# A change to a kernel

A Trainium2 kernel in Tile for eight cores. Each change is traced through the code before it is run; then its result is given, and at the end why.

## The inputs

From the reference program:

~~~python
D_MODEL = 1024
BATCH = 1
SEQ = 512
DEPTH = 2
N_MIXERS = 2
SSM_GROUP = 16
SSM_GROUPS = D_MODEL // SSM_GROUP
SSM_STATE = 64
CONV_WIDTH = 3
FFN_HIDDEN = ((8 * D_MODEL + 3 * 256 - 1) // (3 * 256)) * 256
N_SSM_LAYERS = (DEPTH + 1) // 2
N_CONV_LAYERS = DEPTH // 2
RMS_EPS = 1e-6
DT_MIN = 1e-3
DT_MAX = 1e-1
kernel_name = "hybrid_s5_shortconv_adaln"
~~~

The reference program's inputs, by name, type and shape, before any split over the cores:

~~~text
x: bfloat16 [1, 512, 1024]
c: bfloat16 [1, 1024]
norm1_g: bfloat16 [2, 1024]
norm2_g: bfloat16 [2, 1024]
w_ada: bfloat16 [2, 1024, 6144]
b_ada: bfloat16 [2, 6144]
ssm_a_re: bfloat16 [1, 64, 64]
ssm_a_im: bfloat16 [1, 64, 64]
ssm_log_step: bfloat16 [1, 64]
ssm_b_re: bfloat16 [1, 64, 64, 16]
ssm_b_im: bfloat16 [1, 64, 64, 16]
ssm_c_re: bfloat16 [1, 64, 16, 64]
ssm_c_im: bfloat16 [1, 64, 16, 64]
ssm_d: bfloat16 [1, 1024]
ssm_w_out: bfloat16 [1, 1024, 2048]
conv_w_in: bfloat16 [1, 1024, 3072]
conv_w: bfloat16 [1, 3, 1024]
conv_w_out: bfloat16 [1, 1024, 1024]
w_ffn_in: bfloat16 [2, 1024, 5632]
w_ffn_out: bfloat16 [2, 2816, 1024]
final_g: bfloat16 [1024]
~~~

## The kernel

This version passes the check below.

~~~python
from contextlib import ExitStack
import concourse.bass as bass
from concourse import mybir
F32 = mybir.dt.float32
BF16 = mybir.dt.bfloat16
AF = mybir.ActivationFunctionType
ALU = mybir.AluOpType
D = 1024
L = 512
H = 2
TH = L // H
FS = 352
FT = (128, 128, 96)
T = 8
NC = L // T
CH = NC // H
MAGIC = 12582912.0
TWO_PI = 6.283185307179586
C1 = 6.28125
C2 = 0.0019350051879882812
C3 = TWO_PI - C1 - C2
EPS = 1e-6
def input_shard_spec():
    c = ("core_a", "core_b", "hbm")
    return {
        "conv_w_out": (None, None, c),
        "w_ffn_out": (None, None, c),
        "ssm_a_re": (None, c, None),
        "ssm_a_im": (None, c, None),
        "ssm_log_step": (None, c),
        "ssm_b_re": (None, c, None, None),
        "ssm_b_im": (None, c, None, None),
        "ssm_c_re": (None, c, None, None),
        "ssm_c_im": (None, c, None, None),
        "ssm_d": (None, c),
        "conv_w": (None, None, c),
        "norm1_g": (None, c),
        "norm2_g": (None, c),
        "final_g": (c,),
    }
def kernel(tc, ins, outs):
    nc = tc.nc
    out = outs[0]
    v, s, g, te, sy = nc.vector, nc.scalar, nc.gpsimd, nc.tensor, nc.sync
    with (
        tc.sbuf_pool(name="const", bufs=1) as cp,
        tc.sbuf_pool(name="wts", bufs=1) as wp,
        tc.sbuf_pool(name="xch", bufs=1) as xp,
        tc.psum_pool(name="ps", bufs=8) as pp,
        ExitStack() as stack,
        tc.manual_schedule(),
    ):
        ep_cm = tc.sbuf_pool(name="early", bufs=1)
        ep = ep_cm.__enter__()
        def psum(shape, dt=F32, name="ps"):
            return pp.tile(shape, dt, name=name, tag="ps")
        ident_f = cp.tile([128, 128], F32, name="ident_f")
        ident = cp.tile([128, 128], BF16, name="ident")
        ones_f = cp.tile([128, 128], F32, name="ones_f")
        ones_b = cp.tile([128, 1], BF16, name="ones_b")
        mhalf = cp.tile([128, 4], F32, name="mhalf")
        mult = cp.tile([128, 74], F32, name="mult")
        BS = ep.tile([128, 2, 9, 4, 2, 16], BF16, name="BS")
        CC = ep.tile([128, 2, 9, 4, 2, 16], BF16, name="CC")
        KB = ep.tile([128, 8, 128], BF16, name="KB")
        U32 = mybir.dt.uint32
        v.memset(ones_f[:], 1.0)
        g.affine_select(out=ident_f[:], in_=ones_f[:], pattern=[[1, 128]], compare_op=ALU.is_equal,
                        fill=0.0, base=0, channel_multiplier=-1)
        g.iota(mult[:, 0:9], pattern=[[1, 9]], base=0, channel_multiplier=0, allow_small_or_imprecise_dtypes=True)
        g.iota(mult[:, 10:74], pattern=[[8, 64]], base=0, channel_multiplier=0, allow_small_or_imprecise_dtypes=True)
        v.memset(mult[:, 9:10], 0.5)
        v.memset(ones_b[:], 1.0)
        pair_f = cp.tile([2, 128], F32, name="pair_f")
        pair = cp.tile([2, 128], BF16, name="pair")
        g.affine_select(out=pair_f[:], in_=ones_f[0:2, :], pattern=[[1, 128]], compare_op=ALU.is_ge,
                        fill=0.0, base=0, channel_multiplier=-64)
        g.affine_select(out=pair[:], in_=pair_f[:], pattern=[[-1, 128]], compare_op=ALU.is_ge,
                        fill=0.0, base=63, channel_multiplier=64)
        magic_c = cp.tile([128, 2], F32, name="magic_c")
        v.memset(magic_c[:, 0:1], MAGIC)
        v.memset(magic_c[:, 1:2], -MAGIC)
        g.memset(CC[:].rearrange("p a b c d e -> p (a b c d e)").bitcast(U32), 0)
        v.memset(mhalf[:], -0.5)
        eps_c = cp.tile([128, 1], F32, name="eps_c")
        v.memset(eps_c[:], EPS)
        v.memset(BS[:].rearrange("p a b c d e -> p (a b c d e)").bitcast(U32), 0)
        v.tensor_copy(out=ident[:], in_=ident_f[:])
        ls24 = cp.tile([2, 4], BF16, name="ls24")
        s.dma_start(out=ls24[:], in_=ins["ssm_log_step"][0].rearrange("(q e) -> e q", e=2))
        warm = cp.tile([128, 1], F32, name="warm")
        s.activation(out=warm[:], in_=ones_f[:, 0:1], func=AF.Exp)
        rowsC = cp.tile([8, 128], BF16, name="rowsC")
        rowsA = cp.tile([14, 128], BF16, name="rowsA")
        rowsD = cp.tile([7, 128], BF16, name="rowsD")
        colS = cp.tile([128, 2, 4], BF16, name="colS")
        xo = wp.tile([128, 4, 128], BF16, name="xo")
        Bri = cp.tile([128, 2, 4, 16], BF16, name="Bri")
        Cin = ep.tile([128, 2, 64], BF16, name="Cin")
        xv = ins["x"][0].rearrange("(t p) d -> p t d", p=128)
        wada = wp.tile([128, 6, 8, 128], BF16, name="wada")
        wada1 = wp.tile([128, 8, 768], BF16, name="wada1")
        adav = ins["w_ada"].rearrange("l (k p) (m c) -> p l m k c", p=128, m=6)
        adav1 = ins["w_ada"][1].rearrange("(k p) n -> p k n", p=128)
        def load_ada(m, after=False):
            if after:
                g.memset(wada[:, m, 0, 0:1], 0.0)
            sy.dma_start(out=wada[:, m], in_=adav[:, 0, m, :, bass.ds(own, 128)])
        def load_ada1():
            for k in (0, 4):
                sy.dma_start(out=wada1[:, k : k + 4, :], in_=adav1[:, k : k + 4, bass.ds(pid * 768, 768)])
        sy.dma_start(out=colS[:, 1, :], in_=ins["ssm_a_im"][0].rearrange("(q e) p -> (e p) q", e=2))
        sy.dma_start(out=colS[:, 0, :], in_=ins["ssm_a_re"][0].rearrange("(q e) p -> (e p) q", e=2))
        s.dma_start(out=rowsC[:], in_=ins["c"].rearrange("o (k p) -> (o k) p", p=128))
        sy.dma_start(out=Bri[:, 0], in_=ins["ssm_b_re"][0].rearrange("(q e) p h -> (e p) q h", e=2))
        s.dma_start(out=Bri[:, 1], in_=ins["ssm_b_im"][0].rearrange("(q e) p h -> (e p) q h", e=2))
        wglu = wp.tile([128, 8, 2, 128], BF16, name="wglu")
        wfi = [wp.tile([128, 8, 2, FS], BF16, name="wfi0"), None]
        wfo = [wp.tile([128, 8, 3, 128], BF16, name="wfo0"), None]
        def load_fo(l, kt, after=False, eng=sy):
            r = FT[kt]
            if after:
                g.memset(wfo[l][0:r, 0, kt, 0:1], 0.0)
            ov = ins["w_ffn_out"][l].rearrange("(r f) c -> f r c", r=8)
            eng.dma_start(out=wfo[l][0:r, :, kt, :], in_=ov[kt * 128 : kt * 128 + r])
        load_fo(0, 0, eng=s)
        pid = sy.partition_id()
        own = pid * 128
        sy.dma_start(out=xo[:], in_=xv[:, :, bass.ds(own, 128)])
        load_ada(0)
        load_ada(1)
        for r, nm in enumerate(("ssm_c_re", "ssm_c_im")):
            g.dma_start(out=Cin[:, r, :], in_=ins[nm][0].rearrange("g h p -> (g h) p"))
        pid_g = g.partition_id()
        g.dma_start(
            out=rowsA[0:6, :],
            in_=ins["b_ada"][0].rearrange("(m c) -> m c", m=6)[:, bass.ds(pid_g * 128, 128)],
        )
        g.dma_start(out=rowsA[6:8, :], in_=ins["norm1_g"][:, :])
        g.dma_start(out=rowsA[8:14, :], in_=ins["b_ada"][1].rearrange("(b c) -> b c", c=128)[bass.ds(pid_g * 6, 6), :])
        g.dma_start(out=rowsD[0:2, :], in_=ins["norm2_g"][:, :])
        g.dma_start(out=rowsD[2:3, :], in_=ins["ssm_d"][:, :])
        g.dma_start(out=rowsD[3:6, :], in_=ins["conv_w"][0])
        g.dma_start(out=rowsD[6:7, :], in_=ins["final_g"].rearrange("(o c) -> o c", o=1))
        gv = ins["ssm_w_out"][0].rearrange("(k p) (m c) -> p k m c", p=128, m=2)
        wci = wp.tile([128, 8, 3, 128], BF16, name="wci")
        wco = wp.tile([128, 8, 128], BF16, name="wco")
        def load_fi(l, m, after=False, ks=(0, 4)):
            fv = ins["w_ffn_in"][l].rearrange("(k p) (m c) -> p k m c", p=128, m=2)
            for k in ks:
                if after:
                    g.memset(wfi[l][:, k, m, 0:1], 0.0)
                sy.dma_start(out=wfi[l][:, k : k + 4, m, :], in_=fv[:, k : k + 4, m, bass.ds(pid * FS, FS)])
        cvv = ins["conv_w_in"][0].rearrange("(k p) (m c) -> p k m c", p=128, m=3)
        def load_ci(m):
            g.memset(wci[:, 0, m, 0:1], 0.0)
            sy.dma_start(out=wci[:, :, m, :], in_=cvv[:, :, m, bass.ds(own, 128)])
        def load_co():
            g.memset(wco[:, 0, 0:1], 0.0)
            sy.dma_start(out=wco[:], in_=ins["conv_w_out"][0].rearrange("(k p) c -> p k c", p=128))
        src, dst, names = {}, {}, []
        def xbuf(n, ss, ds_, dt, share=None, ssrc=None):
            names.append(n)
            src[n] = ssrc if ssrc is not None else xp.tile(ss, dt, name=f"s_{n}")
            dst[n] = dst[share] if share else xp.tile(ds_, dt, name=f"d_{n}")
        xbuf("s0", [128, 4], [128, 8, 4], F32)
        xbuf("md0", [128, 1], [128, 8, 1], F32)
        xbuf("md1", [128, 6], [128, 8, 6], F32)
        for h in range(H):
            for n, sh in (("y", None), ("x1", None), ("x2", None), ("cv", "y"), ("x3", "x1")):
                xbuf(f"{n}{h}", [128, TH], [128, 8, TH], BF16, share=sh and f"{sh}{h}")
            for i in range(1, 4):
                xbuf(f"s{i}{h}", [128, 2], [128, 8, 2], F32)
            for l in range(2):
                for i in range(3):
                    xbuf(f"a{l}{i}{h}", [FT[i], TH], [FT[i], 8, TH], BF16, share=f"a0{i}{h}" if l else None)
            xbuf(f"sf{h}", [128, 2], [128, 8, 2], F32)
            xbuf(f"fin{h}", [128, 256], [128, 8, 256], BF16)
        uniq = list({id(t): t for t in dst.values()}.values())
        with tc.collective(replica_groups=[list(range(8))], sems=len(names),
                           shared_outs=[t[:] for t in uniq]) as cc:
            sem = dict(zip(names, cc.sems))
            def send(n):
                inc = cc.remote_dma_broadcast_einops(dst[n][:], src[n][:], remote_sem=sem[n], repeat="R p f -> S p R f")
                cc.wait_inc(sem[n], inc, acquire=[dst[n][:]])
            def t4(name, shape=(128, 4), dt=F32):
                return cp.tile(list(shape), dt, name=name)
            psB = psum([128, 4])
            te.matmul(psB[:], lhsT=pair[:], rhs=ls24[:], start=True, stop=True)
            dt = t4("dt")
            s.activation(out=dt[:], in_=psB[:], func=AF.Exp)
            lri = t4("lri", (128, 3, 4))
            v.tensor_scalar_mul(out=lri[:, 1], in0=colS[:, 1], scalar1=1.0 / TWO_PI)
            v.tensor_copy(out=lri[:, 2], in_=colS[:, 1])
            v.tensor_scalar_min(out=lri[:, 0], in0=colS[:, 0], scalar1=-1e-4)
            psC = psum([128, 8], BF16)
            te.transpose(psC[:], rowsC[:], ident[0:8, 0:8])
            tc8, hc8 = t4("tc8", (128, 8)), t4("hc8", (128, 8))
            cact = t4("cact", (128, 8), BF16)
            sqd, den, lrid = t4("sqd", (128, 3, 4)), t4("den"), t4("lrid", (128, 2, 4))
            xt = t4("xt", (128, 2, 4))
            v.tensor_tensor(out=sqd[:], in0=lri[:], in1=lri[:], op=ALU.mult)
            v.tensor_tensor(out=xt[:], in0=lri[:, 0:2], in1=dt[:].unsqueeze(1).to_broadcast([128, 2, 4]), op=ALU.mult)
            v.tensor_tensor(out=den[:], in0=sqd[:, 0], in1=sqd[:, 2], op=ALU.add)
            xx, th = xt[:, 0], xt[:, 1]
            kk, rn = t4("kk"), t4("rn")
            v.tensor_scalar_add(out=kk[:], in0=th, scalar1=MAGIC)
            v.reciprocal(out=den[:], in_=den[:])
            v.scalar_tensor_tensor(out=rn[:], in0=kk[:], scalar=-MAGIC, in1=th, op0=ALU.add, op1=ALU.subtract)
            earg = t4("earg", (128, 4, 9))
            v.tensor_tensor(out=earg[:], in0=mult[:, 0:9].unsqueeze(1).to_broadcast([128, 4, 9]),
                            in1=xx.unsqueeze(2).to_broadcast([128, 4, 9]), op=ALU.mult)
            tnh, mag = t4("tnh"), t4("mag", (128, 4, 9))
            s.activation(out=tnh[:], in_=xx, func=AF.Tanh, scale=0.5)
            s.activation(out=mag[:], in_=earg[:], func=AF.Exp)
            s.activation(out=tc8[:], in_=psC[:], func=AF.Tanh, scale=0.5)
            s.activation(out=hc8[:], in_=psC[:], func=AF.Copy, scale=0.5)
            ang = ep.tile([128, 2, 4, 10], F32, name="ang")
            rnd = ep.tile([128, 2, 4, 10], F32, name="rnd")
            ang2 = ep.tile([128, 4, 64], F32, name="ang2")
            rnd2 = ep.tile([128, 4, 64], F32, name="rnd2")
            WB, Bb = t4("WB", (128, 2, 4, 16)), t4("Bb", (128, 2, 4, 16))
            m1, m2 = t4("m1", (128, 2, 4, 16)), t4("m2", (128, 2, 4, 16))
            om, am0, ss = t4("om"), t4("am0"), t4("ss")
            def qb(a):
                return a.unsqueeze(1).unsqueeze(3).to_broadcast([128, 2, 4, 16])
            v.tensor_tensor(out=ang[:, 0], in0=mult[:, 0:10].unsqueeze(1).to_broadcast([128, 4, 10]),
                            in1=rn[:].unsqueeze(2).to_broadcast([128, 4, 10]), op=ALU.mult)
            v.tensor_tensor(out=lrid[:], in0=lri[:, 0:3:2], in1=den[:].unsqueeze(1).to_broadcast([128, 2, 4]), op=ALU.mult)
            v.tensor_scalar(out=om[:], in0=tnh[:], scalar1=-1.0, scalar2=1.0, op0=ALU.mult, op1=ALU.add)
            v.tensor_scalar_add(out=ang[:, 1], in0=ang[:, 0], scalar1=-0.25)
            v.tensor_tensor(out=m1[:], in0=Bri[:], in1=qb(lrid[:, 0]), op=ALU.mult)
            v.tensor_scalar_add(out=rnd[:], in0=ang[:], scalar1=MAGIC)
            v.reciprocal(out=om[:], in_=om[:])
            v.tensor_tensor(out=m2[:], in0=Bri[:], in1=qb(lrid[:, 1]), op=ALU.mult)
            v.scalar_tensor_tensor(out=ang[:], in0=rnd[:], scalar=-MAGIC, in1=ang[:], op0=ALU.add, op1=ALU.subtract)
            v.scalar_tensor_tensor(out=om[:], in0=tnh[:], scalar=2.0, in1=om[:], op0=ALU.mult, op1=ALU.mult)
            v.scalar_tensor_tensor(out=cact[:], in0=tc8[:], scalar=1.0, in1=hc8[:], op0=ALU.add, op1=ALU.mult)
            trig1 = t4("trig1", (128, 2, 4, 10))
            s.activation(out=trig1[:], in_=ang[:], func=AF.Sin, scale=6.283185)
            g.tensor_tensor(out=ang2[:], in0=mult[:, 10:74].unsqueeze(1).to_broadcast([128, 4, 64]),
                            in1=rn[:].unsqueeze(2).to_broadcast([128, 4, 64]), op=ALU.mult)
            Cin2 = ep.tile([128, 2, 2, 64], BF16, name="Cin2")
            g.tensor_copy(out=Cin2[:], in_=Cin[:].unsqueeze(2).to_broadcast([128, 2, 2, 64]))
            ssq = src["s0"]
            junk = ep.tile([128, 128], BF16, name="junk")
            for t in range(4):
                s.activation(out=junk[:], in_=xo[:, t], func=AF.Square, accum_out=ssq[:, t : t + 1])
            send("s0")
            load_ada(3, after=True)
            for m in (4, 2, 5):
                load_ada(m)
            for m in (1, 0):
                sy.dma_start(out=wglu[:, :, m, :], in_=gv[:, :, m, bass.ds(own, 128)])
            load_fi(0, 0)
            load_fi(0, 1)
            s.activation(out=rnd2[:], in_=ang2[:], func=AF.Identity, bias=magic_c[:, 0:1])
            s.activation(out=rnd2[:], in_=rnd2[:], func=AF.Identity, bias=magic_c[:, 1:2])
            g.tensor_tensor(out=ang2[:], in0=rnd2[:], in1=ang2[:], op=ALU.subtract)
            g.memset(KB[:].rearrange("p a b -> p (a b)").bitcast(U32), 0)
            v.tensor_tensor(out=WB[:, 0], in0=m1[:, 0], in1=m2[:, 1], op=ALU.add)
            v.tensor_tensor(out=WB[:, 1], in0=m1[:, 1], in1=m2[:, 0], op=ALU.subtract)
            A = t4("A", (128, 2, 4, 9))
            v.tensor_tensor(out=am0[:], in0=om[:], in1=trig1[:, 1, :, 1], op=ALU.mult)
            v.tensor_tensor(out=ss[:], in0=trig1[:, 0, :, 9], in1=trig1[:, 0, :, 9], op=ALU.mult)
            v.tensor_tensor(out=A[:], in0=trig1[:, :, :, 0:9],
                            in1=mag[:].unsqueeze(1).to_broadcast([128, 2, 4, 9]), op=ALU.mult)
            Aim, Are = A[:, 0], A[:, 1]
            v.scalar_tensor_tensor(out=am0[:], in0=ss[:], scalar=-2.0, in1=am0[:], op0=ALU.mult, op1=ALU.add)
            nAre = t4("nAre", (128, 4, 9))
            v.tensor_scalar_mul(out=nAre[:], in0=Are, scalar1=-1.0)
            v.tensor_tensor(out=m2[:], in0=WB[:], in1=qb(Aim[:, :, 1]), op=ALU.mult)
            v.tensor_tensor(out=m1[:], in0=WB[:], in1=qb(am0[:]), op=ALU.mult)
            v.tensor_tensor(out=Bb[:, 0], in0=m1[:, 0], in1=m2[:, 1], op=ALU.subtract)
            v.tensor_tensor(out=Bb[:, 1], in0=m1[:, 1], in1=m2[:, 0], op=ALU.add)
            rs0 = t4("rs0")
            p1, p2, p3, p4 = (ep.tile([128, 8, 4, 16], F32, name=f"p{i}") for i in range(1, 5))
            def bpow(a):
                return a[:, :, 0:8].rearrange("p q j -> p j q").unsqueeze(3).to_broadcast([128, 8, 4, 16])
            def bb(r):
                return Bb[:, r].unsqueeze(1).to_broadcast([128, 8, 4, 16])
            EH = [slice(0, 64), slice(64, 128)]
            v.tensor_tensor(out=p1[:], in0=bb(0), in1=bpow(Are), op=ALU.mult)
            v.tensor_tensor(out=p2[:], in0=bb(1), in1=bpow(Aim), op=ALU.mult)
            for e, ps_ in enumerate(EH):
                v.tensor_tensor(out=BS[ps_, 0, 0:8, :, e, :], in0=p1[ps_], in1=p2[ps_], op=ALU.subtract)
            v.tensor_tensor(out=p4[:], in0=bb(1), in1=bpow(Are), op=ALU.mult)
            v.tensor_tensor(out=p3[:], in0=bb(0), in1=bpow(Aim), op=ALU.mult)
            v.reduce_sum(out=rs0[:], in_=dst["s0"][:].rearrange("p r t -> p t r"), axis=mybir.AxisListType.X)
            v.tensor_scalar(out=rs0[:], in0=rs0[:], scalar1=1.0 / D, scalar2=EPS, op0=ALU.mult, op1=ALU.add)
            def heat0(n):
                ph = psum([128, 512], F32, name="ph")
                for _ in range(n):
                    te.matmul(ph[:], lhsT=ident[:], rhs=xo[:].rearrange("p a b -> p (a b)"), start=True, stop=True)
            psA = psum([128, 14], BF16)
            te.transpose(psA[:], rowsA[:], ident[0:14, 0:14])
            colA = t4("colA", (128, 21))
            s.copy(out=colA[:, 0:14], in_=psA[:])
            mods = t4("mods", (128, 12))
            def ada(m):
                pm = psum([128, 1])
                for k in range(8):
                    te.matmul(pm[:], lhsT=wada[:, m, k, :], rhs=cact[:, k : k + 1], start=(k == 0), stop=(k == 7))
                s.activation(out=mods[:, m : m + 1], in_=pm[:], func=AF.Identity, bias=colA[:, m : m + 1])
            def mod(l, m):
                return mods[:, l * 6 + m : l * 6 + m + 1]
            def aff(dst, l, m, gcol):
                gc = colA[:, gcol : gcol + 1]
                s.activation(out=dst, in_=mod(l, m), func=AF.Identity, scale=gc, bias=gc)
            ada(0)
            CT = t4("CT", (128, 2, 4, 16))
            pcs = []
            for r in (1, 0):
                pc = psum([128, 128], BF16)
                te.transpose(pc[:], Cin2[:, r].rearrange("p e c -> p (e c)"), ident[:])
                for e, ps_ in enumerate(EH):
                    pcs.append((r, e, ps_, pc[ps_].rearrange("p (q e h) -> p q e h", q=4, e=2)[:, :, e, :]))
            for r, e, ps_, a in pcs:
                s.copy(out=CT[ps_, r], in_=a)
            psD = psum([128, 7], BF16)
            te.transpose(psD[:], rowsD[:], ident[0:7, 0:7])
            ada(1)
            a0 = t4("a0", (128, 1))
            aff(a0[:], 0, 1, 6)
            s.copy(out=colA[:, 14:21], in_=psD[:])
            for r, e, ps_, a in pcs:
                s.activation(out=CC[ps_, r, 0, :, e, :], in_=a, func=AF.Copy, scale=-1.0 if r else 1.0)
            c1, c2, c3, c4 = (ep.tile([128, 8, 4, 16], F32, name=f"cc{i}") for i in range(4))
            def cpow(a):
                return a[:, :, 1:9].rearrange("p q j -> p j q").unsqueeze(3).to_broadcast([128, 8, 4, 16])
            def cb(r):
                return CT[:, r].unsqueeze(1).to_broadcast([128, 8, 4, 16])
            g.tensor_tensor(out=c3[:], in0=cb(1), in1=cpow(nAre[:]), op=ALU.mult)
            g.tensor_tensor(out=rs0[:], in0=rs0[:], in1=mhalf[:], op=ALU.pow)
            g.tensor_tensor(out=c4[:], in0=cb(0), in1=cpow(Aim), op=ALU.mult)
            for e, ps_ in enumerate(EH):
                g.tensor_tensor(out=CC[ps_, 1, 1:9, :, e, :], in0=c3[ps_], in1=c4[ps_], op=ALU.subtract)
            trig2 = ep.tile([128, 2, 4, 64], F32, name="trig2")
            sinh = ep.tile([128, 4, 64], F32, name="sinh")
            cosT, sinT = trig2[:, 1], trig2[:, 0]
            BT = ep.tile([128, 2, 8, 128], BF16, name="BT")
            def transposes(r):
                pts = []
                for j0 in range(0, 8, 4):
                    pt = psum([128, 4, 128], BF16)
                    for j in range(4):
                        te.transpose(pt[:, j, :], BS[:, r, j0 + j].rearrange("p a b c -> p (a b c)"), ident[:])
                    pts.append(pt)
                return pts
            heat0(3)
            for j, pt in enumerate(transposes(0)):
                s.copy(out=BT[:, 0, 4 * j : 4 * j + 4, :], in_=pt[:])
            heat0(3)
            for e, ps_ in enumerate(EH):
                v.tensor_tensor(out=BS[ps_, 1, 0:8, :, e, :], in0=p3[ps_], in1=p4[ps_], op=ALU.add)
            s.activation(out=sinT, in_=ang2[:], func=AF.Sin, scale=6.283185)
            s.activation(out=sinh[:], in_=ang2[:], func=AF.Sin, scale=3.1415925)
            s.activation(out=sinh[:], in_=sinh[:], func=AF.Square)
            s.activation(out=cosT, in_=sinh[:], func=AF.Copy, scale=-2.0, bias=1.0)
            pts = transposes(1)
            s.copy(out=BT[:, 1, 0:4, :], in_=pts[0][:])
            xs = t4("xs", (128, 4, 128), BF16)
            px = psum([128, 4, 128], BF16)
            for t in range(4):
                v.tensor_scalar_mul(out=xs[:, t], in0=xo[:, t], scalar1=rs0[:, t : t + 1])
                te.transpose(px[:, t, :], xs[:, t], ident[:])
            hT = ep.tile([128, T, NC], BF16, name="hT")
            s.activation(out=hT[:], in_=px[:].rearrange("p a b -> p (a b)").rearrange("p (c t) -> p t c", t=T),
                         func=AF.Identity, scale=a0[:], bias=mod(0, 0))
            v.tensor_tensor(out=c1[:], in0=cb(0), in1=cpow(Are), op=ALU.mult)
            v.tensor_copy(out=BT[:, 1, 4:8, :], in_=pts[1][:])
            v.tensor_tensor(out=c2[:], in0=cb(1), in1=cpow(Aim), op=ALU.mult)
            for e, ps_ in enumerate(EH):
                g.tensor_tensor(out=CC[ps_, 0, 1:9, :, e, :], in0=c1[ps_], in1=c2[ps_], op=ALU.subtract)
            T1 = ep.tile([128, 2, 4, NC], F32, name="T1", tag="p1")
            T2 = ep.tile([128, 2, 4, NC], F32, name="T2", tag="p2")
            Sq = [psum([128, 2, NC]) for _ in range(4)]
            for r in range(2):
                for q in range(4):
                    qs = slice(32 * q, 32 * q + 32)
                    for t in range(T):
                        te.matmul(Sq[q][:, r, :], lhsT=BT[qs, r, T - 1 - t, :], rhs=hT[qs, t, :],
                                  start=(t == 0), stop=(t == T - 1))
            rho = ep.tile([128, 2, 4, NC], F32, name="rho")
            s.copy(out=rho[:], in_=mag[:, :, 8].unsqueeze(1).unsqueeze(3).to_broadcast([128, 2, 4, NC]))
            dgd = t4("dgd", (128, 128), BF16)
            s.activation(out=dgd[:], in_=ident_f[:], func=AF.Copy, scale=colA[:, 16:17])
            for q in range(4):
                v.tensor_tensor(out=T1[:, :, q], in0=Sq[q][:], in1=cosT[:, q].unsqueeze(1).to_broadcast([128, 2, NC]), op=ALU.mult)
                v.tensor_tensor(out=T2[:, :, q], in0=Sq[q][:], in1=sinT[:, q].unsqueeze(1).to_broadcast([128, 2, NC]), op=ALU.mult)
            pk = psum([128, 8, 32], F32)
            for j in range(8):
                for q in range(4):
                    qs = slice(32 * q, 32 * q + 32)
                    for r in range(2):
                        te.matmul(pk[qs, j, :], lhsT=BS[:, r, j, q].rearrange("p a b -> p (a b)"),
                                  rhs=CC[:, r, 0, q].rearrange("p a b -> p (a b)"), start=(r == 0),
                                  stop=(r == 1 and j > 0), skip_group_check=True)
                    if j == 0:
                        te.matmul(pk[qs, 0, :], lhsT=dgd[:, qs], rhs=ident[:, qs], start=False, stop=True, skip_group_check=True)
            for q in range(4):
                qs = slice(32 * q, 32 * q + 32)
                s.copy(out=KB[qs, :, qs], in_=pk[qs])
            v.memset(rho[:, :, :, 0:1], 0.0)
            W = ep.tile([128, 2, 4, NC], F32, name="W", tag="p3")
            v.tensor_tensor(out=W[:, 0], in0=T1[:, 0], in1=T2[:, 1], op=ALU.add)
            v.tensor_tensor(out=W[:, 1], in0=T1[:, 1], in1=T2[:, 0], op=ALU.subtract)
            V = ep.tile([128, 2, 4, NC], F32, name="V", tag="p4")
            v.tensor_tensor_scan(out=V[:].rearrange("p a b c -> p (a b c)"), data0=rho[:].rearrange("p a b c -> p (a b c)"),
                                 data1=W[:].rearrange("p a b c -> p (a b c)"), initial=0.0, op0=ALU.mult, op1=ALU.add)
            for m in (3, 4, 2, 5):
                ada(m)
            s.copy(out=src["md0"][:], in_=mod(0, 3))
            send("md0")
            xr = [cp.tile([128, L], F32, name=f"xr{i}") for i in range(4)]
            px2 = psum([128, 4, 128], BF16)
            for t in range(4):
                te.transpose(px2[:, t, :], xo[:, t], ident[:])
            s.copy(out=xr[0][:], in_=px2[:].rearrange("p a b -> p (a b)"))
            Y = [psum([128, T, CH], F32, name="Y") for _ in range(H)]
            for h in range(H):
                for j in range(T):
                    te.matmul(Y[h][:, j:T, :], lhsT=KB[:, j, :], rhs=hT[:, 0 : T - j, h * CH : (h + 1) * CH],
                              start=(j == 0), stop=False, skip_group_check=True)
            s.activation(out=warm[:], in_=ones_f[:, 0:1], func=AF.Gelu_apprx_tanh)
            X = ep.tile([128, 2, 4, NC + 1], BF16, name="X")
            v.memset(X[:, :, :, 0:1], 0.0)
            U1 = [ep.tile([128, 2, 4, CH], F32, name=f"U1{h}") for h in range(H)]
            U2 = [ep.tile([128, 2, 4, CH], F32, name=f"U2{h}") for h in range(H)]
            for h in range(H):
                cs = slice(h * CH, (h + 1) * CH)
                cbt = cosT[:, :, cs].unsqueeze(1).to_broadcast([128, 2, 4, CH])
                sbt = sinT[:, :, cs].unsqueeze(1).to_broadcast([128, 2, 4, CH])
                v.tensor_tensor(out=U1[h][:], in0=V[:, :, :, cs], in1=cbt, op=ALU.mult)
                (g if h else v).tensor_tensor(out=U2[h][:], in0=V[:, :, :, cs], in1=sbt, op=ALU.mult)
                if h == 0:
                    xs_ = slice(1, 1 + CH)
                    v.tensor_tensor(out=X[:, 0, :, xs_], in0=U1[h][:, 0], in1=U2[h][:, 1], op=ALU.subtract)
                    v.tensor_tensor(out=X[:, 1, :, xs_], in0=U1[h][:, 1], in1=U2[h][:, 0], op=ALU.add)
            xs_ = slice(1 + CH, 1 + 2 * CH)
            v.tensor_tensor(out=X[:, 0, :, xs_], in0=U1[1][:, 0], in1=U2[1][:, 1], op=ALU.subtract)
            v.tensor_tensor(out=X[:, 1, :, xs_], in0=U1[1][:, 1], in1=U2[1][:, 0], op=ALU.add)
            for h in range(H):
                cs = slice(h * CH, (h + 1) * CH)
                for q in range(4):
                    qs = slice(32 * q, 32 * q + 32)
                    for t in range(T):
                        for r in range(2):
                            te.matmul(Y[h][qs, t, :], lhsT=CC[:, r, t + 1, q].rearrange("p a b -> p (a b)"),
                                      rhs=X[:, r, q, cs], start=False, stop=True, skip_group_check=True)
                s.activation(out=src[f"y{h}"][:].rearrange("p (c t) -> p t c", t=T), in_=Y[h][:],
                             func=AF.Gelu_apprx_tanh)
                send(f"y{h}")
            load_fo(0, 1, after=True)
            ep_cm.__exit__(None, None, None)
            kp = stack.enter_context(tc.sbuf_pool(name="work", bufs=2, reuse_waits="tile"))
            wl = stack.enter_context(tc.sbuf_pool(name="late", bufs=1, reuse_waits="tile"))
            wfi[1] = wl.tile([128, 8, 2, FS], BF16, name="wfi1")
            wfo[1] = wl.tile([128, 8, 3, 128], BF16, name="wfo1")
            norms = ((0, 4, 3, 14), (1, 1, 0, 7), (1, 4, 3, 15))
            g1h = cp.tile([128, 1], F32, name="g1h")
            gates = (g1h[:], mod(0, 5), mod(1, 2))
            av = cp.tile([128, 3], F32, name="av")
            gav = cp.tile([128, 3], F32, name="gav")
            shb = cp.tile([128, 3, 8], BF16, name="shb")
            xa_ = [cp.tile([128, L], F32, name=f"xa{i}") for i in range(2)]
            def norm_gain(i):
                l, ms, mb, gc = norms[i]
                aff(av[:, i : i + 1], l, ms, gc)
                s.activation(out=gav[:, i : i + 1], in_=av[:, i : i + 1], func=AF.Copy, scale=gates[i])
            def prescale(i):
                s.activation(out=xa_[i % 2][:], in_=xr[i][:], func=AF.Copy, scale=av[:, i : i + 1])
            s.activation(out=g1h[:], in_=mod(0, 2), func=AF.Copy, scale=0.5)
            norm_gain(0)
            prescale(0)
            s.activation(out=warm[:], in_=ones_f[:, 0:1], func=AF.Silu)
            v.tensor_copy(out=shb[:, 0], in_=dst["md0"][:, :, 0])
            def bias_of(w, ni, cols, b):
                pb = psum([128, len(cols)])
                v.memset(pb[:], 0.0)
                for i, (m, c0, cn) in enumerate(cols):
                    for k in range(8):
                        te.matmul(pb[0:cn, i : i + 1], lhsT=w[:, k, m, c0 : c0 + cn], rhs=shb[:, ni, k : k + 1],
                                  start=(k == 0), stop=(k == 7), skip_group_check=True)
                v.tensor_copy(out=b[:], in_=pb[:])
            fcols = [(m, 128 * i, FT[i]) for i in range(3) for m in range(2)]
            bf = [None, None]
            def heat(n):
                ph = psum([128, 512], F32, name="ph")
                for _ in range(n):
                    te.matmul(ph[:], lhsT=ident[:], rhs=wglu[:, 0:2].rearrange("p a b c -> p (a b c)"), start=True, stop=True)
            def rms_cols(sname):
                rs = kp.tile([128, 2], F32, name="rs")
                v.reduce_sum(out=rs[:], in_=dst[sname][:].rearrange("p r t -> p t r"), axis=mybir.AxisListType.X)
                v.tensor_scalar(out=rs[:], in0=rs[:], scalar1=1.0 / D, scalar2=EPS, op0=ALU.mult, op1=ALU.add)
                g.tensor_tensor(out=rs[:], in0=rs[:], in1=mhalf[:, 0:2], op=ALU.pow)
                return rs
            def rms_diag(rs):
                dg = kp.tile([128, 2, 128], F32, name="dg")
                v.tensor_tensor(out=dg[:], in0=ident_f[:].unsqueeze(1).to_broadcast([128, 2, 128]),
                                in1=rs[:].unsqueeze(2).to_broadcast([128, 2, 128]), op=ALU.mult)
                return dg
            def rms_rows(dg):
                pr = psum([128, TH])
                te.matmul(pr[:], lhsT=ones_f[:], rhs=dg[:].rearrange("p a b -> p (a b)"), start=True, stop=True)
                rb = kp.tile([128, TH], F32, name="rb")
                s.copy(out=rb[:], in_=pr[:])
                return rb
            def mm8(w, xa, c0, cn, m):
                p = psum([128, TH])
                for k in range(8):
                    te.matmul(p[0:cn], lhsT=w[:, k, m, c0 : c0 + cn], rhs=xa[:, k, :], start=(k == 0), stop=(k == 7))
                return p
            def ffn_in(l, h, xname, dg, b, hooks=(), rpos=1):
                xa = dst[xname]
                rb = None
                hooks = dict(hooks)
                def hook(k):
                    if k in hooks:
                        hooks[k]()
                ps = []
                def finish(i):
                    n = FT[i]
                    pg, pu = ps[2 * i], ps[2 * i + 1]
                    an = f"a{l}{i}{h}"
                    tg = kp.tile([128, TH], F32, name="tg")
                    v.tensor_tensor(out=tg[0:n], in0=pg[0:n], in1=rb[0:n], op=ALU.mult)
                    sg = kp.tile([128, TH], F32, name="sg")
                    s.activation(out=sg[0:n], in_=tg[0:n], func=AF.Silu, bias=b[0:n, 2 * i : 2 * i + 1])
                    tu = kp.tile([128, TH], F32, name="tu")
                    v.tensor_tensor(out=tu[0:n], in0=pu[0:n], in1=rb[0:n], op=ALU.mult)
                    hook(20 + i)
                    v.scalar_tensor_tensor(out=src[an][:], in0=tu[0:n], scalar=b[0:n, 2 * i + 1 : 2 * i + 2],
                                           in1=sg[0:n], op0=ALU.add, op1=ALU.mult)
                    send(an)
                    hook(10 + i)
                done = 0
                for j in range(6):
                    ps.append(mm8(wfi[l], xa, 128 * (j // 2), FT[j // 2], j % 2))
                    hook(j)
                    if j == rpos:
                        rb = rms_rows(dg() if callable(dg) else dg)
                    while rb is not None and 2 * done + 1 <= j:
                        finish(done)
                        done += 1
            def residual(i, pz, h):
                hs = slice(h * TH, (h + 1) * TH)
                xn, sn = f"x{i + 1}{h}", f"s{i + 1}{h}"
                xb = xa_[i % 2]
                v.scalar_tensor_tensor(out=src[xn][:], in0=pz, scalar=gav[:, i : i + 1], in1=xb[:, hs], op0=ALU.mult, op1=ALU.add)
                send(xn)
                v.scalar_tensor_tensor(out=xr[i + 1][:, hs], in0=pz, scalar=gates[i], in1=xr[i][:, hs], op0=ALU.mult, op1=ALU.add)
                sq = kp.tile([128, TH], BF16, name="sq")
                s.activation(out=sq[:], in_=xr[i + 1][:, hs], func=AF.Square)
                def stat():
                    pst = psum([128, 2])
                    for t in range(2):
                        te.matmul(pst[:, t : t + 1], lhsT=sq[:, t * 128 : t * 128 + 128], rhs=ones_b[:], start=True, stop=True)
                    s.copy(out=src[sn][:], in_=pst[:])
                    send(sn)
                return stat
            stats = []
            pgv = []
            bf[0] = cp.tile([128, 6], F32, name="bf0")
            bias_of(wfi[0], 0, fcols, bf[0])
            heat(2)
            for h in range(H):
                ya = dst[f"y{h}"]
                pg = mm8(wglu, ya, 0, 128, 1)
                pv = mm8(wglu, ya, 0, 128, 0)
                tg = kp.tile([128, TH], F32, name="tg")
                s.activation(out=tg[:], in_=pg[:], func=AF.Tanh, scale=0.5)
                mix = kp.tile([128, TH], F32, name="mix")
                v.scalar_tensor_tensor(out=mix[:], in0=tg[:], scalar=1.0, in1=pv[:], op0=ALU.add, op1=ALU.mult)
                if h == 1:
                    stats[0]()
                stats.append(residual(0, mix[:], h))
            heat(7)
            stats[1]()
            box = {}
            load_fo(0, 2, after=True)
            load_ada1()
            pid_s = s.partition_id()
            def ada1():
                pm = psum([128, 6])
                v.memset(pm[:], 0.0)
                for i in range(6):
                    for k in range(8):
                        te.matmul(pm[:, i : i + 1], lhsT=wada1[:, k, 128 * i : 128 * i + 128], rhs=cact[:, k : k + 1],
                                  start=(k == 0), stop=(k == 7), skip_group_check=True)
                v.tensor_tensor(out=src["md1"][:], in0=pm[:], in1=colA[:, 8:14], op=ALU.add)
                send("md1")
            def mods1():
                blk = dst["md1"][:].rearrange("p r i -> p (r i)").rearrange("p (m j) -> p m j", j=8)
                s.copy(out=mods[:, 6:12].unsqueeze(2), in_=blk[:, :, bass.ds(pid_s, 1)])
                for i in range(2):
                    s.copy(out=shb[:, 1 + i], in_=blk[:, 3 * i, :])
            def pre0():
                box["dg0"] = rms_diag(rms_cols("s10"))
            def next_cols(sname):
                def f():
                    box["rs1"] = rms_cols(sname)
                return f
            def next_diag():
                box["dg1"] = rms_diag(box["rs1"])
            ffn_in(0, 0, "x10", lambda: box["dg0"], bf[0],
                   [(0, pre0), (10, next_cols("s11")), (11, next_diag), (12, lambda: (load_ci(1), load_ci(2)))])
            ffn_in(0, 1, "x11", lambda: box["dg1"], bf[0],
                   [(3, ada1), (12, lambda: load_ci(0))])
            mods1()
            norm_gain(1)
            prescale(1)
            stats = []
            for h in range(H):
                po = psum([128, TH])
                for i in range(3):
                    for r in range(8):
                        te.matmul(po[:], lhsT=wfo[0][0 : FT[i], r, i, :], rhs=dst[f"a0{i}{h}"][:, r, :],
                                  start=(i == 0 and r == 0), stop=(i == 2 and r == 7))
                    if h == 1 and i == 0:
                        stats[0]()
                stats.append(residual(1, po[:], h))
                if h == 0:
                    load_co()
            bc = cp.tile([128, 3], F32, name="bc")
            dgw = cp.tile([128, 3, 128], BF16, name="dgw")
            for j in range(3):
                v.tensor_scalar_mul(out=dgw[:, j], in0=ident_f[:], scalar1=colA[:, 17 + j : 18 + j])
            cvb = cp.tile([128, L + 2], BF16, name="cvb")
            v.memset(cvb[:, 0:2], 0.0)
            def conv_gate(h, pcg, pvv, rb):
                tcg = kp.tile([128, TH], F32, name="tg")
                v.tensor_tensor(out=tcg[:], in0=pcg[:], in1=rb[:], op=ALU.mult)
                scg = kp.tile([128, TH], F32, name="sg")
                s.activation(out=scg[:], in_=tcg[:], func=AF.Identity, bias=bc[:, 1:2])
                tv = kp.tile([128, TH], F32, name="tu")
                v.tensor_tensor(out=tv[:], in0=pvv[:], in1=rb[:], op=ALU.mult)
                v.scalar_tensor_tensor(out=cvb[:, 2 + h * TH : 2 + (h + 1) * TH], in0=tv[:], scalar=bc[:, 2:3],
                                       in1=scg[:], op0=ALU.add, op1=ALU.mult)
            def conv_out(h, pbg, rb):
                pcv = psum([128, TH])
                for j in range(3):
                    te.matmul(pcv[:], lhsT=dgw[:, j], rhs=cvb[:, h * TH + j : h * TH + j + TH], start=(j == 0), stop=(j == 2))
                tb = kp.tile([128, TH], F32, name="mix")
                v.tensor_tensor(out=tb[:], in0=pbg[:], in1=rb[:], op=ALU.mult)
                v.scalar_tensor_tensor(out=src[f"cv{h}"][:], in0=tb[:], scalar=bc[:, 0:1], in1=pcv[:],
                                       op0=ALU.add, op1=ALU.mult)
                send(f"cv{h}")
            xa, xb_ = dst["x20"], dst["x21"]
            heat(4)
            pcg = mm8(wci, xa, 0, 128, 1)
            rsA = rms_cols("s20")
            stats[1]()
            load_fi(1, 0, after=True)
            norm_gain(2)
            prescale(2)
            pvv = mm8(wci, xa, 0, 128, 2)
            bias_of(wci, 1, [(m, 0, 128) for m in range(3)], bc)
            dgA = rms_diag(rsA)
            pbg = mm8(wci, xa, 0, 128, 0)
            rb = rms_rows(dgA)
            conv_gate(0, pcg, pvv, rb)
            rsB = rms_cols("s21")
            pcg1 = mm8(wci, xb_, 0, 128, 1)
            conv_out(0, pbg, rb)
            dgB = rms_diag(rsB)
            pvv1 = mm8(wci, xb_, 0, 128, 2)
            rb1 = rms_rows(dgB)
            pbg1 = mm8(wci, xb_, 0, 128, 0)
            conv_gate(1, pcg1, pvv1, rb1)
            conv_out(1, pbg1, rb1)
            load_fi(1, 1, after=True)
            grow = cp.tile([128, 2, 128], F32, name="grow")
            def last_rows():
                dgg = kp.tile([128, 2, 128], F32, name="dg")
                for j, col in enumerate((mod(1, 5), colA[:, 20:21])):
                    v.tensor_scalar_mul(out=dgg[:, j], in0=ident_f[:], scalar1=col)
                pgr = psum([128, 256])
                te.matmul(pgr[:], lhsT=ones_f[:], rhs=dgg[:].rearrange("p a b -> p (a b)"), start=True, stop=True)
                s.copy(out=grow[:].rearrange("p a b -> p (a b)"), in_=pgr[:])
            def fold_out(i):
                n = FT[i]
                v.tensor_tensor(out=wfo[1][0:n, :, i, :], in0=wfo[1][0:n, :, i, :],
                                in1=grow[0:n, 0].unsqueeze(1).to_broadcast([n, 8, 128]), op=ALU.mult)
            stats = []
            bf[1] = cp.tile([128, 6], F32, name="bf1")
            for h in range(H):
                ca = dst[f"cv{h}"]
                po = psum([128, TH])
                for k in range(8):
                    te.matmul(po[:], lhsT=wco[:, k], rhs=ca[:, k, :], start=(k == 0), stop=(k == 7))
                stats.append(residual(2, po[:], h))
                if h == 0:
                    bias_of(wfi[1], 2, fcols, bf[1])
                    heat(2)
            stats[0]()
            heat(2)
            def pre0():
                box["rs0"] = rms_cols("s30")
                stats[1]()
                load_fo(1, 0, after=True)
                load_fo(1, 1)
                load_fo(1, 2)
            def pre1():
                box["dg0"] = rms_diag(box["rs0"])
            ffn_in(1, 0, "x30", lambda: box["dg0"], bf[1],
                   [(1, pre0), (2, pre1), (10, next_cols("s31")), (11, next_diag), (12, last_rows)], 2)
            ffn_in(1, 1, "x31", lambda: box["dg1"], bf[1], [(20, lambda: fold_out(0)), (10, lambda: fold_out(1)), (11, lambda: fold_out(2))])
            root = cp.tile([128, 2], F32, name="root")
            s.activation(out=root[:, 0:1], in_=ones_f[:, 0:1], func=AF.Sqrt)
            for h in range(H):
                po = [psum([128, 128]) for _ in range(2)]
                for t in range(2):
                    ts = slice(h * TH + t * 128, h * TH + t * 128 + 128)
                    te.matmul(po[t][:], lhsT=xr[3][:, ts], rhs=ident_f[:], start=True, stop=False, skip_group_check=True)
                for i in range(3):
                    for t in range(2):
                        for r in range(8):
                            te.matmul(po[t][:], lhsT=dst[f"a1{i}{h}"][:, r, t * 128 : t * 128 + 128],
                                      rhs=wfo[1][0 : FT[i], r, i, :], start=False, stop=(i == 2 and r == 7),
                                      skip_group_check=True)
                fs, zs = src[f"sf{h}"], src[f"fin{h}"]
                q4 = kp.tile([128, 128], BF16, name="q4")
                for t in range(2):
                    s.activation(out=q4[:], in_=po[t][:], func=AF.Square, accum_out=fs[:, t : t + 1])
                    v.tensor_tensor(out=zs[:, 128 * t : 128 * t + 128], in0=po[t][:], in1=grow[:, 1], op=ALU.mult)
                send(f"sf{h}")
                send(f"fin{h}")
            for h in range(H):
                fd = dst[f"fin{h}"]
                tot = kp.tile([128, 2], F32, name="tot")
                v.reduce_sum(out=tot[:], in_=dst[f"sf{h}"][:].rearrange("p r t -> p t r"),
                             axis=mybir.AxisListType.X)
                s.activation(out=tot[:], in_=tot[:], func=AF.Sqrt, scale=1.0 / D, bias=eps_c[:])
                v.reciprocal(out=tot[:], in_=tot[:])
                for t in range(2):
                    ot = kp.tile([128, 8, 128], BF16, name=f"ot{h}{t}", bufs=1)
                    zin = fd[:, :, t * 128 : t * 128 + 128]
                    r0 = h * TH + t * 128
                    v.tensor_scalar_mul(out=ot[:], in0=zin, scalar1=tot[:, t : t + 1])
                    (sy if t == 0 else s).dma_start(out=out[0, r0 : r0 + 128, :], in_=ot[:].rearrange("p a b -> p (a b)"))
~~~

## The check

Each version is built for the chip and then run in the instruction-level simulator with its race detector on. The run must end, and the outputs must be finite and agree with the reference within bounds. A version can fail by a data race, a semaphore race, a deadlock, NaN or inf, wrong values, a read of memory that it has not written, or a refusal by the build. The simulator fills memory that was never written with NaN and refuses most reads of bytes that still belong to an earlier tile. Tile gives a tile its slot at its first write; tiles of one tag take their slots in the order in which the code first writes them, while other ready work may be reordered; a deadlock over slots is found when the kernel is built.

## Change 1, to the kernel above

~~~diff
--- before.py
+++ after.py
@@ -483,6 +483,22 @@
                         te.matmul(pb[0:cn, i : i + 1], lhsT=w[:, k, m, c0 : c0 + cn], rhs=shb[:, ni, k : k + 1],
                                   start=(k == 0), stop=(k == 7), skip_group_check=True)
                 v.tensor_copy(out=b[:], in_=pb[:])
+            def bias_rows(w, ni, l):
+                rows = cp.tile([1, 2, FS], F32, name=f"brow{l}")
+                for m in range(2):
+                    pr = psum([1, FS])
+                    for k in range(8):
+                        te.matmul(pr[:], lhsT=shb[:, ni, k : k + 1], rhs=w[:, k, m, :], start=(k == 0), stop=(k == 7))
+                    s.copy(out=rows[:, m], in_=pr[:])
+                bf[l] = cp.tile([128, 6], F32, name=f"bf{l}")
+                def cols():
+                    pb = psum([128, 6])
+                    v.memset(pb[:], 0.0)
+                    for i, (m, c0, cn) in enumerate(fcols):
+                        te.matmul(pb[0:cn, i : i + 1], lhsT=rows[:, m, c0 : c0 + cn], rhs=ones_f[0:1, 0:1],
+                                  start=True, stop=True, skip_group_check=True)
+                    v.tensor_copy(out=bf[l][:], in_=pb[:])
+                return cols
             fcols = [(m, 128 * i, FT[i]) for i in range(3) for m in range(2)]
             bf = [None, None]
             def heat(n):
@@ -561,9 +577,7 @@
                 return stat
             stats = []
             pgv = []
-            bf[0] = cp.tile([128, 6], F32, name="bf0")
-            bias_of(wfi[0], 0, fcols, bf[0])
-            heat(2)
+            heat(4)
             for h in range(H):
                 ya = dst[f"y{h}"]
                 pg = mm8(wglu, ya, 0, 128, 1)
@@ -575,7 +589,7 @@
                 if h == 1:
                     stats[0]()
                 stats.append(residual(0, mix[:], h))
-            heat(7)
+            bcols = bias_rows(wfi[0], 0, 0)
             stats[1]()
             box = {}
             load_fo(0, 2, after=True)
@@ -604,7 +618,7 @@
             def next_diag():
                 box["dg1"] = rms_diag(box["rs1"])
             ffn_in(0, 0, "x10", lambda: box["dg0"], bf[0],
-                   [(0, pre0), (10, next_cols("s11")), (11, next_diag), (12, lambda: (load_ci(1), load_ci(2)))])
+                   [(0, pre0), (1, bcols), (10, next_cols("s11")), (11, next_diag), (12, lambda: (load_ci(1), load_ci(2)))])
             ffn_in(0, 1, "x11", lambda: box["dg1"], bf[0],
                    [(3, ada1), (12, lambda: load_ci(0))])
             mods1()
@@ -652,6 +666,7 @@
             rsA = rms_cols("s20")
             stats[1]()
             load_fi(1, 0, after=True)
+            load_fi(1, 1)
             norm_gain(2)
             prescale(2)
             pvv = mm8(wci, xa, 0, 128, 2)
@@ -669,7 +684,6 @@
             pbg1 = mm8(wci, xb_, 0, 128, 0)
             conv_gate(1, pcg1, pvv1, rb1)
             conv_out(1, pbg1, rb1)
-            load_fi(1, 1, after=True)
             grow = cp.tile([128, 2, 128], F32, name="grow")
             def last_rows():
                 dgg = kp.tile([128, 2, 128], F32, name="dg")
@@ -683,7 +697,8 @@
                 v.tensor_tensor(out=wfo[1][0:n, :, i, :], in0=wfo[1][0:n, :, i, :],
                                 in1=grow[0:n, 0].unsqueeze(1).to_broadcast([n, 8, 128]), op=ALU.mult)
             stats = []
-            bf[1] = cp.tile([128, 6], F32, name="bf1")
+            last_rows()
+            heat(2)
             for h in range(H):
                 ca = dst[f"cv{h}"]
                 po = psum([128, TH])
@@ -691,8 +706,7 @@
                     te.matmul(po[:], lhsT=wco[:, k], rhs=ca[:, k, :], start=(k == 0), stop=(k == 7))
                 stats.append(residual(2, po[:], h))
                 if h == 0:
-                    bias_of(wfi[1], 2, fcols, bf[1])
-                    heat(2)
+                    bcols = bias_rows(wfi[1], 2, 1)
             stats[0]()
             heat(2)
             def pre0():
@@ -704,7 +718,7 @@
             def pre1():
                 box["dg0"] = rms_diag(box["rs0"])
             ffn_in(1, 0, "x30", lambda: box["dg0"], bf[1],
-                   [(1, pre0), (2, pre1), (10, next_cols("s31")), (11, next_diag), (12, last_rows)], 2)
+                   [(1, pre0), (2, pre1), (3, bcols), (10, next_cols("s31")), (11, next_diag)], 2)
             ffn_in(1, 1, "x31", lambda: box["dg1"], bf[1], [(20, lambda: fold_out(0)), (10, lambda: fold_out(1)), (11, lambda: fold_out(2))])
             root = cp.tile([128, 2], F32, name="root")
             s.activation(out=root[:, 0:1], in_=ones_f[:, 0:1], func=AF.Sqrt)
~~~

### Trace

**Step 1, the hunks.**
- Hunk 1 adds `bias_rows`: a `cp` tile `brow{l}` [1, 2, 352] F32, two "ps" tiles [1, 352], `bf[l]` created inside, and a returned `cols()` with one "ps" tile [128, 6].
- Hunk 2 drops the layer-0 `bias_of`; `heat(2)` becomes `heat(4)`.
- Hunk 3 replaces `heat(7)` by `bcols = bias_rows(wfi[0], 0, 0)`.
- Hunk 4 adds hook `(1, bcols)` to `ffn_in(0, 0, ...)`.
- Hunks 5 and 6 move `load_fi(1, 1)` up and drop its `after=True`.
- Hunk 7 moves `last_rows()` ahead of the `wco` loop, adds `heat(2)` and drops the `bf[1]` allocation.
- Hunk 8 replaces the layer-1 `bias_of` and its heat by `bcols = bias_rows(wfi[1], 2, 1)`.
- Hunk 9 adds `(3, bcols)` and drops `(12, last_rows)`, with `rpos` still 2.

**Step 2, operands of `bias_rows`.** The stationary operand `shb[:, ni, k : k + 1]` is [128, 1] bf16 and the moving one `w[:, k, m, :]` is [128, 352] bf16. The output is [1, 352] fp32, 1408 bytes, inside one 2 KiB bank. The k=0 matmul has `start`, k=7 has `stop`, and each m has its own tile. ScalarE then copies PSUM to SBUF, which it may do. Legal.

**Step 3, operands of `cols`.** `rows[:, m, c0 : c0 + cn]` is [1, cn] fp32 against `ones_f[0:1, 0:1]`, so K=1, M=cn, N=1. Both start at partition 0. For i=0 it covers columns 0:128 of m=0; for i=3, m=1, 128:256; for i=5, m=1, 256:352, cn=96. The row ends at 352, as FS does.
Six groups with `start=True` share one bank. Does a later one spoil an earlier one? Each group is a single matmul, and a `first_mm` clears bits, not data, as the Trainium skill's PSUM page states. Partitions 96:128 of columns 4 and 5 keep the memset zero. This closes.

**Step 4, space.** `brow0` and `brow1` add 2816 bytes each, 5632 in all. In bytes before padding: `cp` about 24078 before and 29710 now, `wp` 55296, `xp` 70604, `early` 46736. The sum is 202346 against about 208 KiB, 212992, usable on trn2. More than 10 KB is left for padding. After `early` closes, `late` takes 17408 and `work` roughly 22 KB, which is less than `early` took. Space is no obstacle.

**Step 5, layer 0 order.** `bias_rows(wfi[0], 0, 0)` runs after `v.tensor_copy(out=shb[:, 0], in_=dst["md0"][:, :, 0])` and sets `bf[0]` before the argument `bf[0]` of `ffn_in(0, 0, ...)` is evaluated, so the argument is not None.
Inside the loop, j=0 appends ps[0] and runs `pre0`. j=1 appends ps[1], then `hook(j)` runs `cols()`, which writes all of `bf[0]`. Only then `if j == rpos:` (rpos 1) makes `rb`, and `finish(0)` reads `b[0:n, 0:1]` and `b[0:n, 1:2]`. Write precedes read. The live PSUM tiles there are ps[0], ps[1], pb, then pr: four of eight slots, and pb is emptied by the copy on VectorE before `finish(0)` on that queue.

**Step 6, the unguarded load.** `load_fi(1, 0, after=True)` does g memsets on `wfi[1][:, k, 0, 0:1]`, then DMAs on sy. `load_fi(1, 1)` now follows on sy with no memset of its own. Could it land on bytes that still belong to `early`? The tile takes its slot at the first g memset, which carries the tile's reuse wait; the m=0 DMA on sy overlaps that memset's byte and must wait for it, and sy issues the m=1 DMA afterwards. The wait happens on the issuing sequencer before dispatch, so the later issue comes behind it. Closed by the `g.memset(wfi[l][:, k, m, 0:1], 0.0)` of m=0.

**Step 7, `last_rows` early.** It reads `mod(1, 5)`, written by `s.copy(out=mods[:, 6:12].unsqueeze(2), ...)` in `mods1()` long before, and `colA[:, 20:21]`, written from `psD`. Its `dg` tile comes third after `dgA` and `dgB`, both consumed by their `rms_rows`. `grow` is created just above the definition. `fold_out` still reads it later.

**Step 8, layer 1 order.** `bias_rows(wfi[1], 2, 1)` runs at h=0 of the `wco` loop. It reads `shb[:, 2]` from `mods1()` and writes `brow1`. `bf[1]` is created there as a fresh tile, but nothing writes it; its only writer is `v.tensor_copy(out=bf[l][:], in_=pb[:])` inside `cols()`.
When does `cols()` run against the first reader, with hooks at 1, 2, 3 and `rpos` 2?
- j=0: ps[0]; no hook; `rb` is None.
- j=1: ps[1]; `pre0`; `rb` is None.
- j=2: ps[2]; `pre1`; then `rb = rms_rows(...)`. The `while` test with done=0 is `1 <= 2`, so `finish(0)` runs now.
- j=3: ps[3]; only now `cols()`; then `finish(1)`.

`finish(0)` issues `s.activation(out=sg[0:n], ..., bias=b[0:n, 0:1])` and the `scalar_tensor_tensor` with `scalar=b[0:n, 1:2]`, where `b` is `bf[1]`. Both come in the code before its first write. Dependencies follow the traced order, so the later copy can only become a write after these reads; nothing can bring it forward. The removed `bias_of(wfi[1], 2, fcols, bf[1])` used to write `bf[1]` ahead of the call. `bf1` is its own `cp` tile, so layer 0's values in `bf0` are not there either.

**Step 9, the remainder.** From `finish(1)` on, and in `ffn_in(1, 1, ...)`, `bf[1]` has been written. PSUM at j=3 holds ps[2], ps[3] and pb, plus whatever of `finish(0)` is still draining, within eight slots; no slot cycle shows.

**Step 10, weighing.** One fault stands: columns 0 and 1 of `bf[1]` are read at j=2 and first written at j=3, on every schedule. The read meets a tile that has no written bytes, so an unwritten read is expected first. If it were let through, the NaN fill would enter `sg` and `a100` and surface as NaN, the second possibility. Layer 0 and the moved loads hold.

Verdict before the run: it reads memory that it has not written, or goes out of bounds (chance of passing: 3 in 100).

### Result

The version read memory that it had not written, or went out of bounds.

~~~text
concourse.bass_interp.WorkerFailure: Worker process crashed during simulation: 2 (exit code 1), 3 (exit code 1), 4 (exit code 1), 5 (exit code 1), 6 (exit code 1), 7 (exit code 1), 8 (exit code 1)
Worker 2 raised RuntimeError: Attempt to read data for sbuf tensor bf1_1496 (id: 221) accessed memory that's uninitialized
(The other workers' errors are in this exception's `raised`, and on stderr.)
~~~

## Trying a fix

Step 8 of the trace already found this fault. The message's sbuf tensor bf1_1496 is the tile bf1 that bias_rows makes for l=1; finish(0) reads it at j=2, while hook 3 writes it at j=3. The repair must run cols() before that j=2 finish; layer 0 already does.

~~~diff
--- before.py
+++ after.py
@@ -719,5 +719,5 @@
                 box["dg0"] = rms_diag(box["rs0"])
             ffn_in(1, 0, "x30", lambda: box["dg0"], bf[1],
-                   [(1, pre0), (2, pre1), (3, bcols), (10, next_cols("s31")), (11, next_diag)], 2)
+                   [(0, bcols), (1, pre0), (2, pre1), (10, next_cols("s31")), (11, next_diag)], 2)
             ffn_in(1, 1, "x31", lambda: box["dg1"], bf[1], [(20, lambda: fold_out(0)), (10, lambda: fold_out(1)), (11, lambda: fold_out(2))])
             root = cp.tile([128, 2], F32, name="root")
~~~

Hook 0 runs cols() after ps[0] and before the first finish, so all six columns of bf[1] are copied before any read. brow1 is complete by then, because bias_rows ran in the wco loop. PSUM holds ps[0] and pb there, well inside eight slots, and no SBUF is added. The remaining risk is a second fault hidden behind the first: the unguarded m=1 load or the early last_rows, both of which the trace found sound. Chance of passing: 88 in 100.

The patched version passed the check.

The run confirms that writing `bf[1]` in hook 0 cures the unwritten read; the patched version was not run on a chip. Nothing of the change is taken out. In TensorE's queue the six column matmuls now stand ahead of the products for ps[1], ps[2] and ps[3], though hook 2 would already be in time. The layer-0 call needs no mending. The moved load and the early `last_rows()` were not tested alone.

## Why change 1 failed

The deciding rule comes from the code of `ffn_in`: hooks run in trip order, and within a trip `finish` follows `hook(j)` once `rb` exists and both products of its pair have been appended. In the first kernel `bias_of(wfi[1], 2, fcols, bf[1])`, which the change removed, had written the tile before the call. A chip would be harmed too: by the code it would add leftover SBUF bytes as biases (not run).

The trace in hindsight. Step 8 decided it. Recounted and found to hold: the space total of 202346 bytes, its parts 29710, 55296, 70604 and 46736, and the row range 256:352. The patched version keeps the `brow` tiles, the unguarded `load_fi(1, 1)` and the early `last_rows()`. Its pass settles for the checker, not for the chip, that steps 2 to 7 hide no fault; it does not test each reason given there. The NaN named second in step 10 would have come from the same unwritten read and is gone with it.

To carry over. When a write is moved into a hook of a loop that also runs its consumers, walk the trips by number and compare the hook's trip with the first consumer's trip, and within one trip which of the two runs first, for each call's own start parameter: hook 1 with `rpos` 1 was in time here, hook 3 with `rpos` 2 was not.
